# Transformer layer with convolution and attention branches and gated feed-forward block

A Trainium2 kernel in Tile, and a series of changes to it. Each change is traced through the code, then its result is given.

The kernel runs one layer over 2048 tokens in four chunks of 512: `stage_a` projects, `stage_taps` and `stage_tail` form the convolution branch, `stage_b` the attention, `stage_w` and `stage_ws` the output projection with its norms, and `stage_pre`, `stage_p1` and `stage_p2` the feed-forward block as seven-product block multiplications. Most fp32 operands are split into a high and a low part, and TensorE then forms three matmuls per product into PSUM while ScalarE, VectorE and GpSimd split, scale and add. Stages are Python generators: `run` steps a main one, adds its yields to `clk`, and pumps side lanes, each a first-in first-out list with its own rate. SBUF tiles share the slots that `BUFS` gives each tag, and DRAM tiles such as `hn_scr`, `w_tsum` and `lo_tsum` carry data between stages. A read is ordered behind the writes traced before it, so the order in which the lanes are traced decides what a load sees.

## The inputs

The reference program's inputs, by name, type and shape:

~~~text
x: float32 [1, 2048, 1024]
mix_pre_g: float32 [1024]
mix_post_g: float32 [1024]
ffn_pre_g: float32 [1024]
ffn_post_g: float32 [1024]
w_in: float32 [1024, 1792]
conv_dw: float32 [31, 512]
conv_dw_b: float32 [512]
conv_ln_g: float32 [512]
conv_ln_b: float32 [512]
w_conv_pw: float32 [512, 512]
attn_sinks: float32 [8]
rel_bias: float32 [32, 8]
w_out: float32 [1024, 1024]
w_gate: float32 [1024, 2816]
w_up: float32 [1024, 2816]
w_down: float32 [2816, 1024]
~~~

## The kernel

This version passes the check below. Parts that the changes do not touch are left out, as marked.

~~~python
import math
from contextlib import ExitStack, contextmanager
import numpy as np
import concourse.bacc as bacc
import concourse.bass as bass
import concourse.tile as tile
from concourse import bass_utils, mybir
from concourse._compat import with_exitstack
from concourse.masks import make_identity
F32 = mybir.dt.float32
F32R = mybir.dt.float32r
BF16 = mybir.dt.bfloat16
I8 = mybir.dt.int8
I32 = mybir.dt.int32
AF = mybir.ActivationFunctionType
ALU = mybir.AluOpType
PSUM = bass.MemoryType.PSUM
DRAM = bass.MemoryType.DRAM
S = 2048
D = 1024
DFF = 2816
P = 128
T = 512
NT = S // T
KC = D // P
NF = DFF // P
TAPS = 31
HALO = TAPS - 1
EPS = 1e-6
AHEAD_OF_ALL = 1 << 20
NEG = -1e30
@with_exitstack
def layer_kernel(ctx, tc, x, xT, cols, rows, sinks, relb, onehot, w_in, w_pw, w_out, w_gate, w_up, w_down, out):
    nc = tc.nc
    ctx.enter_context(nc.allow_non_contiguous_dma(reason="broadcast and skewed constant loads"))
    cst = ctx.enter_context(tc.tile_pool(name="cst", bufs=1))
    sb = ctx.enter_context(tc.tile_pool(name="sb", bufs=1))
    ps = ctx.enter_context(tc.tile_pool(name="ps", bufs=1, space=PSUM))
    dr = ctx.enter_context(tc.tile_pool(name="dr", bufs=1, space=DRAM))
    uid = [0]
    lab = ["X0"]
    def nm(s):
        uid[0] += 1
        return f"{s}@{lab[0]}_{uid[0]}"
    BUFS = dict(x=4, p=4, wx=1, gb=2, hl=8, ql=4, chl=5, mid=4, mb=2, fa=4, at=2, fc=3, glu=2, yt=1, raw=2, w=6, vd=2)
    def t_(tag, shape, dt=F32):
        return sb.tile(list(shape), dt, tag=tag, name=nm(tag), bufs=BUFS[tag])
    def f4(tag, shape=(P, D)):
        return t_(tag, shape)
    def f2(tag, shape=(P, T)):
        return t_(tag, shape)
    def hl(tag):
        return t_(tag, (P, 2, T), F32R)
    def sm(n, dt=F32):
        kind = "A" if lab[0][0] == "G" else lab[0][0]
        return sb.tile([P, 8], dt, tag="sm" + kind, name=nm("sm"), bufs={"C": 8, "W": 4}.get(kind, 16))[:, 0:n]
    def bank(tag, bufs):
        return ps.tile([P, T], F32, tag=tag, name=nm(tag), bufs=bufs)
    mm = lambda: bank("mm", 4)
    tr = lambda: bank("tr", 3)
    ct = lambda: bank("ct", 1)
    act = nc.scalar.activation
    paced = [False]
    pace = {"main": None, "tied": None}
    def dve(op):
        def emit(*args, **kw):
            r = op(*args, **kw)
            if not paced[0]:
                pace["main"] = r.ins
            elif pace["main"] is not None and pace["main"] is not pace["tied"]:
                tc.add_manual_dep(
# ... lines 72 to 85 left out
    def mat(*args, **kw):
        r = nc.tensor.matmul(*args, **kw)
        if not inlane[0]:
            lead_pe[0] = r
        return r
    @contextmanager
    def first_of_all():
        p0 = tc.cur_priority
        tc.cur_priority = p0 - AHEAD_OF_ALL
        yield
        tc.cur_priority = p0
    readers = [None] * 3
    def read_by(r):
        readers.append(r)
    def behind(r, others):
        for x in others:
            if x is not None:
                tc.add_manual_dep(
# ... lines 104 to 107 left out
                )
    def tied(r):
        if lead_pe[0] is not None and lead_pe[0] is not r:
            after_first(lead_pe[0], r)
        return r
    later = []
    def defer(n, emit):
        later.append([n, emit])
    def run_later():
        for item in later:
            item[0] -= 1
        while later and later[0][0] <= 0:
            later.pop(0)[1]()
    def split_w(raw, tag, low=None, made=False, on_pool=True):
        w = tag if not isinstance(tag, str) else hl(tag)
        if made:
            nc.sync.dma_start(w[:, 1].bitcast(F32), low)
        act(w[:, 0], raw, AF.Copy)
        if not made:
            (ptt if on_pool else vtt)(w[:, 1], raw, w[:, 0].bitcast(F32), ALU.subtract)
            if low is not None:
                (nc.gpsimd if on_pool or lab[0][0] == "W" else nc.sync).dma_start(low, w[:, 1].bitcast(F32))
        return w
    def weight(src, low, made, raw=None, on_pool=True):
        if raw is None:
            raw = t_("raw", (P, 2, T))
            nc.sync.dma_start(raw, src)
        return [split_w(raw[:, n], "w", low[n], made, on_pool) for n in range(2)]
    def kweight(u, made, raw=None):
        hs = weight(w_in[u].rearrange("p (a b) -> p a b", a=2), lo_in[u], made, raw, u < TAPS0)
        return [(hs[k // 4][:, 0, (k % 4) * P : (k % 4 + 1) * P], hs[k // 4][:, 1, (k % 4) * P : (k % 4 + 1) * P]) for k in range(KC)]
    def rsqrt(ssq, n, mean_over, beside_taps=True):
        v = sm(n)
        y = sm(n)
        t = sm(n)
        vts(v, ssq, 1.0 / mean_over, EPS, ALU.mult, ALU.add)
        vts(y.bitcast(I32), v.bitcast(I32), 1, None, ALU.logical_shift_right)
        vts(y.bitcast(I32), y.bitcast(I32), -1, 0x5F3759DF, ALU.mult, ALU.add)
        for _ in range(3):
            if beside_taps:
                ptt(t, y, y, ALU.mult)
                ptt(t, t, v, ALU.mult)
                nc.gpsimd.tensor_scalar(t, t, -0.5, 1.5, ALU.mult, ALU.add)
                ptt(y, t, y, ALU.mult)
            else:
                vtt(t, y, y, ALU.mult)
                stt(t, v, -0.5, t, ALU.mult, ALU.mult)
                stt(y, t, 1.5, y, ALU.add, ALU.mult)
        return y
# ... lines 157 to 166 left out
    def after_first(first, r):
        tc.add_manual_dep(
            r.ins,
            first.ins.name,
            mybir.DependencyInfo(mybir.DependencyClass.NoSync, mybir.DependencyReason.DATA),
            reason="order",
        )
    def three(o, pairs, first=True, last=True):
        n = 3 * len(pairs)
        i = 0
        for (sh, sl), (mh, ml) in pairs:
            for a, b in ((sh, mh), (sh, ml), (sl, mh)):
                mat(o, a, b, start=first and i == 0, stop=last and i == n - 1)
                i += 1
    lo_in = dr.tile([2 * KC - 2, 2, P, T], F32, name="lo_in")
    lo_out = dr.tile([2, KC, P, T], F32, name="lo_out")
    ident = cst.tile([P, P], F32, name="ident")
    make_identity(nc, ident)
    NCOL = cols.shape[1]
    colt = cst.tile([P, NCOL], F32, name="colt")
# ... lines 187 to 196 left out
    ones = cst.tile([P, 1], F32, name="ones")
# ... lines 198 to 206 left out
    lnh = cst.tile([P, 8], F32, name="lnh")
    vts(lnh, colt[:, 20:28], 0.5, None, ALU.mult)
    snk = cst.tile([P, 8], F32, name="snk")
    nc.sync.dma_start(snk, sinks.partition_broadcast(P))
    nsnk = cst.tile([P, 8], F32, name="nsnk")
    vts(nsnk, snk, -1.0, None, ALU.mult)
    mixT = dr.tile([KC, P, S], F32, name="mixT")
    h_scr = dr.tile([S, D], F32, name="h_scr")
    w_join = dr.tile([4, P, D], F32, name="w_join")
    neg = cst.tile([P, 1], F32, name="neg")
    nc.vector.memset(neg, NEG)
    upper = cst.tile([P, P], I8, name="upper")
# ... lines 219 to 222 left out
    kz = cst.tile([P, 2, P + T], F32R, name="kz")
    nc.gpsimd.memset(kz[:, :, 0:P].bitcast(F32), 0.0)
    junk = cst.tile([P, D], BF16, name="junk")
    vtok = cst.tile([P, 5, P], F32, name="vtok")
    glu_scr = dr.tile([4, P, S], F32, name="glu_scr")
    hn_scr = dr.tile([S, D], F32, name="hn_scr")
    y_scr = dr.tile([4, P, S], F32, name="y_scr")
# ... lines 230 to 253 left out
    def sum_squares(t, xs):
# ... lines 255 to 263 left out
        return acc
    def norm_x(t, xs, acc):
        lab[0] = f"A{t}"
        bank_of = mm if t else ct
# ... lines 268 to 300 left out
    def stage_a(t, hn, before_kv, hooks, post=None):
        L = f"A{t}"
# ... lines 303 to 313 left out
        def step(u):
            if u in hooks:
                hooks[u]()
            lab[0] = L
        def glu(c, og, oa):
            lab[0] = L
            th = f2("fa")
# ... lines 321 to 398 left out
    def stage_b(t):
        L = f"B{t}"
# ... lines 401 to 411 left out
                def score(j, n, a, k, g):
                    sl = slice(64 * g, 64 * g + 64)
                    return mat(os[g][:, j], q[2 * ip + j][sl, a, tok], kz[sl, k, win], start=n == 0, stop=n == 2)
# ... lines 415 to 485 left out
            def weigh(kb, g):
                sl = slice(64 * g, 64 * g + 64)
                return mat(o[sl], vtok[:, b + 1, sl] if kb else vd[:, sl], pt[g][:, kb], start=kb == kbs[0], stop=kb == kbs[-1])
# ... lines 489 to 507 left out
    def conv_in(t, c):
# ... lines 509 to 516 left out
        return g, y
    def turner(yt, ycs):
        def turn(c):
            b = ct()
            for s in range(4):
                nc.tensor.transpose(b[:, s * P : (s + 1) * P], ycs[c][:, s * P : (s + 1) * P], ident)
            act(yt[:, :, c * P : (c + 1) * P], b.rearrange("p (s c) -> p s c", c=P), AF.Copy)
        return turn
    def stage_taps(t):
        L = f"C{t}"
        for c in range(4):
            while f"g{t}{c}" not in started:
                yield None
            lab[0] = L
            g, y = conv_in(t, c)
            for j in range(1, TAPS):
                stt(y, g[:, j : j + T], dwh[:, c, j : j + 1], y, ALU.mult, ALU.add)
                yield 0.68
                lab[0] = L
            nc.sync.dma_start(y_scr[c, :, t * T : (t + 1) * T], y)
            yield 0.68
    def stage_tail(t):
        L = f"C{t}"
        lab[0] = L
        yt = t_("yt", (P, 4, 4 * P))
        ycs = []
        turn = turner(yt, ycs)
        for c in range(4):
            lab[0] = L
            y = f2("fc")
            nc.sync.dma_start(y, y_scr[c, :, t * T : (t + 1) * T])
            ycs.append(y)
            turn(c)
            yield 0.5
        yield from conv_tail(t, yt)
    def conv_tail(t, yt):
        L = f"C{t}"
# ... lines 554 to 579 left out
    def spare_tile():
        if not spare:
            spare.append(t_("mb", (P, 2, T)))
        return spare[0]
    def stage_join():
        lab[0] = "J0"
        srcs = [w_out[4 + k].rearrange("p (a b) -> p a b", a=2) for k in range(4)]
        srcs += [w_pw[2 * m : 2 * m + 2].rearrange("m p t -> p m t") for m in range(2)]
        raws = {}
        def load(i):
            if i < len(srcs):
                lab[0] = "J0"
                raws[i] = spare_tile() if i % 2 else f4("wx", (P, 2, T))
                nc.sync.dma_start(raws[i], srcs[i])
        load(0)
        load(1)
        yield JL
        right = []
        for k in range(4):
            for n in range(2):
                lab[0] = "J0"
                right.append(split_w(raws[k][:, n], "mid" if k < 2 else "chl", on_pool=False))
            yield JS
            load(k + 2)
            yield JS
        for mp in range(2):
            lab[0] = "J0"
            pair_ = t_("yt", (P, 2, 2, T), F32R)
            left = [split_w(raws[4 + mp][:, m], pair_[:, m], on_pool=False).rearrange("p a (k c) -> p a k c", c=P) for m in range(2)]
            yield 2
            for m in range(2):
                for n in range(2):
                    lab[0] = "J0"
                    o = ct()
                    three(o, [((left[m][:, 0, k], left[m][:, 1, k]), (right[2 * k + n][:, 0], right[2 * k + n][:, 1])) for k in range(4)])
                    z = f2("fa")
                    act(z, o, AF.Copy, scale=0.5)
                    nc.scalar.dma_start(w_join[2 * mp + m, :, n * T : (n + 1) * T], z)
                    yield 4
                    lab[0] = "J0"
    bias = []
    def stage_x():
        lab[0] = "X0"
        rel = cst.tile([32, 8], F32, name="rel")
# ... lines 624 to 630 left out
        b_scr = dr.tile([8, 2 * P], F32, name="b_scr")
# ... lines 632 to 650 left out
    def ss(s):
        return slice((s % 4) * P, (s % 4 + 1) * P)
    def block_half(acc, units, n, first, L, bank_of, s0=0):
        cs = slice(n * T, (n + 1) * T)
        for i in range(len(acc)):
# ... lines 656 to 663 left out
            yield 0.65 * len(units)
    def load_gb(row):
        gb = []
        for n in range(2):
            t = f2("gb")
            nc.sync.dma_start(t, rows[row, n * T : (n + 1) * T].partition_broadcast(P))
            gb.append(t)
        return gb
    def post_scale(acc, gb, r):
        for n in range(2):
            cs = slice(n * T, (n + 1) * T)
            tied(stt(acc[:, cs], acc[:, cs], r, gb[n], ALU.mult, ALU.mult))
    def stage_w(w, spill, G, atag, htag, mtag, bank_of, norm=None):
        L = f"W{w}"
        lab[0] = L
        acc = [f4(atag) for _ in range(4)]
        def acts(gi, ms=None):
            aa = []
            for m in ms or load(gi):
                a = hl(htag)
                act(a[:, 0], m, AF.Copy)
                vtt(a[:, 1], m, a[:, 0].bitcast(F32), ALU.subtract)
                aa.append([a])
            return aa
        stage = spare_tile() if w == 1 else None
        def load(gi):
            ms = []
            for c in range(G * gi, G * gi + G):
                ms.append(stage[:, c % 2] if w == 1 else f2(mtag))
                nc.sync.dma_start(ms[-1], mixT[c, :, w * T : (w + 1) * T])
            return ms
        first = load(0)
        gb = load_gb(0) if w > 1 else None
        if w != 1:
            yield 5.0 if w == 0 else 8.0
            lab[0] = L
        nxt = acts(0, first)
        for gi in range(KC // G):
            aa = nxt
            for n in range(2):
                lab[0] = L
                if n == 0 and gi + 1 < KC // G:
                    if w < 2 and G * gi + G == 4:
                        ld.until(f"C{w}")
                        lab[0] = L
                    rows_next = load(gi + 1)
                if n == 1 and gi + 1 < KC // G:
                    nxt = acts(gi + 1, rows_next)
                src = w_out[2 * gi : 2 * gi + 2] if gi < 2 else w_join[2 * gi - 4 : 2 * gi - 2]
                ws = weight(src[:, :, n * T : (n + 1) * T].rearrange("c p t -> p c t"),
                            lo_out[n, 2 * gi : 2 * gi + 2], w > 0, on_pool=False)
                yield from block_half(acc, list(zip(aa, ws)), n, gi == 0, L, bank_of)
        tail = norm_w(w, spill, acc, mtag, gb)
        if norm:
            norm(tail)
        else:
            yield from tail
    w_tsum = dr.tile([4, 4, P, T], F32, name="w_tsum")
    lo_tsum = dr.tile([4, 4, P, T], F32, name="lo_tsum")
    OWN = {0: (0, 0), 1: (1, 0), 6: (1, 1)}
    SUM = {2: 1, 3: 2, 4: 3, 5: 0}
    def stage_wsums():
        for k in range(4):
            lab[0] = "W9"
            t = f4("wx", (P, 2, T))
            nc.sync.dma_start(t, w_out[k].rearrange("p (a b) -> p a b", a=2))
            u = [f2("fc") for _ in range(2)]
            for n in range(2):
                nc.sync.dma_start(u[n], w_join[k, :, n * T : (n + 1) * T])
            yield 5
            (b11, b12), (b21, b22) = (t[:, 0], t[:, 1]), u
            for to, o, p_, q_ in ((0, b11, b12, b11), (2, b12, b22, b12), (1, b22, b22, b11), (3, b21, b21, b22)):
                lab[0] = "W9"
                vtt(o, p_, q_, ALU.subtract)
                nc.sync.dma_start(w_tsum[to, k], o)
                yield 1
    def stage_ws(w, norm=None):
        L = f"W{w}"
        lab[0] = L
        acc = [f4("mid") for _ in range(4)]
        def half(c, h):
            m = t_("chl", (P, 2, T))
            nc.sync.dma_start(
                m.rearrange("p a (b t) -> p (a b) t", b=2),
                mixT[4 * c : 4 * c + 4, :, w * T + 2 * P * h : w * T + 2 * P * (h + 1)].rearrange("c p t -> p c t"),
            )
            return m
        m11, m12, m21, m22 = (half(c, h) for h in range(2) for c in range(2))
        gb = load_gb(0)
        raws, wops, aops = {}, {}, {}
        def load(q):
            if q < 14:
                lab[0] = L
                i, kp = q // 2, q % 2
                ks = slice(2 * kp, 2 * kp + 2)
                if i in OWN:
                    c, n = OWN[i]
                    cs = slice(n * T, (n + 1) * T)
                    src, low = (w_join if c else w_out)[ks, :, cs], [lo_out[n, 4 * c + 2 * kp + m] for m in range(2)]
                else:
                    src, low = w_tsum[SUM[i], ks], [lo_tsum[SUM[i], 2 * kp + m] for m in range(2)]
                raw = t_("raw", (P, 2, T))
                nc.sync.dma_start(raw, src.rearrange("c p t -> p c t"))
                raws[q] = raw, low, i in OWN or w == 3
        def split(q):
            if q < 14:
                lab[0] = L
                raw, low, made = raws.pop(q)
                wops[q] = [split_w(raw[:, m], "w", low[m], made, False) for m in range(2)]
        def operand(i, m):
            lab[0] = L
            aops[i] = []
            for kp in range(2):
                a = split_f(m[:, kp], hl("ql"))
                lo(m[:, kp], a, False)
                aops[i].append(a)
        load(0)
# ... lines 781 to 786 left out
        load(2)
        s1 = t_("chl", (P, 2, T))
        vtt(s1, m21, m22, ALU.add)
        vtt(m21, m11, m21, ALU.subtract)
        vtt(m11, s1, m11, ALU.subtract)
        yield 1.0
        lab[0] = L
        operand(1, m12)
        vtt(m12, m12, m11, ALU.subtract)
        late = {1: m11, 2: m21, 3: m22, 4: s1, 5: m12}
        banks = [tr() for _ in range(2)]
        for i in range(7):
            for j in range(2):
                o = banks[j]
                for kp in range(2):
# ... lines 802 to 819 left out
                    if kp:
# ... lines 821 to 829 left out
                        elif i == 3:
                            vtt(c22, o, c12, ALU.subtract)
                        elif i == 4:
                            nc.vector.tensor_copy(c21, o)
# ... lines 834 to 838 left out
                    yield 1.3
        tail = norm_w(w, True, acc, "at", gb)
        if norm:
            norm(tail)
        else:
            yield from tail
    def norm_w(w, spill, acc, mtag, gb):
        L = f"W{w}"
        lab[0] = L
        gb = gb or load_gb(0)
        ssq = sm(4)
        for s in range(4):
            act(junk, acc[s], AF.Square, accum_out=ssq[:, s : s + 1])
            yield 0.5
            lab[0] = L
        r = rsqrt(ssq, 4, D, w < 3)
        yield 3
        lab[0] = L
        ssq2 = sm(4)
        for s in range(4):
            lab[0] = L
            post_scale(acc[s], gb, r[:, s : s + 1])
            r0 = w * T + s * P
            if s == (2 if mtag == "fa" else 0):
                xt = f4("wx")
                nc.sync.dma_start(xt, x[r0 : r0 + P])
                vtt(acc[s], xt, acc[s], ALU.add)
            else:
                for n in range(2):
                    cs = slice(n * T, (n + 1) * T)
                    xt = f2(mtag if s == 1 or w > 1 else "fa")
                    nc.sync.dma_start(xt, x[r0 : r0 + P, cs])
                    vtt(acc[s][:, cs], xt, acc[s][:, cs], ALU.add)
            nc.sync.dma_start(h_scr[r0 : r0 + P], acc[s])
            act(junk, acc[s], AF.Square, accum_out=ssq2[:, s : s + 1])
            yield 5.0
        lab[0] = L
        r2 = rsqrt(ssq2, 4, D, w < 3)
        yield 3
        lab[0] = L
        for s in range(4):
            act(acc[s], acc[s], AF.Copy, scale=r2[:, s : s + 1])
            if spill:
                r0 = w * T + s * P
                nc.scalar.dma_start(hn_scr[r0 : r0 + P], acc[s])
        yield 0.1
        hns[w] = acc
    hns = {}
    def load_cols(w, k, tag):
        t = f2(tag, (P, 4, P))
        nc.sync.dma_start(t, hn_scr[w * T : (w + 1) * T, k * P : (k + 1) * P].rearrange("(s p) c -> p s c", p=P))
        return t
    def split_f(x, w):
        act(w[:, 0], x, AF.Copy)
        return w
    def lo(x, w, on_pool):
        (ptt if on_pool else vtt)(w[:, 1], x, w[:, 0].bitcast(F32), ALU.subtract)
    OPTAG = {
        0: dict(B11=["x"] * 4, B21=["hl"] * 4, T1=["mid", "mid", "mb", "mb"], T2=["ql"] * 4, T3=["p"] * 4,
                T4=["yt", "yt", "mid", "mid"], B22=["hl"] * 4),
        2: dict(B11=["ql"] * 4, B21=["mid"] * 4, T1=["hl"] * 4, T2=["hl"] * 4, T3=["x"] * 4,
                T4=["yt", "yt", "mb", "mb"], B22=["p"] * 4),
    }
    COLTAG = {0: ["fc", "at", "fc", "at"], 2: ["fc", "at", "fc", "at"]}
    def turned(w, k, bank_of, tag):
        c = load_cols(w, k, tag)
        b = bank_of()
        for s in range(4):
            nc.tensor.transpose(b[:, s * P : (s + 1) * P], c[:, s], ident)
        return b
    def op_tile(ws, ops, n, k, spare):
        tag = OPTAG[ws[0]][n][k]
        if tag == "yt":
            if "yt" not in spare:
                spare["yt"] = t_("yt", (P, 2, 2, T), F32R)
            w = spare["yt"][:, k]
        else:
            w = hl(tag)
        ops.setdefault(n, []).append(w)
        return w
    def stage_h_plain(ws, ops, n, off):
        L = f"H{ws[0]}"
        for k in range(4):
            lab[0] = L
            b = turned(ws[0], k + off, tr if ws[0] else ct, COLTAG[ws[0]][k] if ws[0] else "fa")
            u = f2("gb")
            act(u, b, AF.Copy, scale=g_ffn[:, k + off : k + off + 1])
            nc.scalar.dma_start(hT[ws[0] // 2][k + off], u)
            o = op_tile(ws, ops, n, k, {})
            act(o[:, 0], u, AF.Copy)
            lo(u, o, False)
            yield 2.0
    def stage_h_sums(ws, ops):
        L = f"H{ws[0]}"
        spare = {}
        for k in range(4):
            lab[0] = L
            ct_ = COLTAG[ws[0]]
            g1, g2 = g_ffn[:, k : k + 1], g_ffn[:, k + 4 : k + 5]
            own = t_("chl", (P, 2, T))
            nc.sync.dma_start(own, hT[ws[0] // 2][k :: 4].rearrange("j p t -> p j t"))
            own = own[:, 0], own[:, 1]
            b12 = turned(ws[1], k, tr, ct_[2])
            b22 = turned(ws[1], k + 4, tr, ct_[3])
            r = t_("chl", (P, 2, T))
            t = t_("chl", (P, 2, T))
            act(r[:, 1], b12, AF.Copy, scale=g1)
            b = op_tile(ws, ops, "B22", k, spare)
            act(b[:, 0], b22, AF.Copy, scale=g2)
            yield 1.5
            lab[0] = L
            stt(r[:, 0], b12, g1, own[0], ALU.mult, ALU.subtract)
            stt(t[:, 0], b22, g2, r[:, 0], ALU.mult, ALU.subtract)
            stt(r[:, 1], b22, g2, r[:, 1], ALU.mult, ALU.subtract)
            stt(b[:, 1], b22, g2, b[:, 0].bitcast(F32), ALU.mult, ALU.subtract)
            vtt(t[:, 1], own[1], t[:, 0], ALU.subtract)
            yield 3
            for n, x in (("T1", r[:, 0]), ("T2", t[:, 0]), ("T3", r[:, 1]), ("T4", t[:, 1])):
                lab[0] = L
                o = op_tile(ws, ops, n, k, spare)
                act(o[:, 0], x, AF.Copy)
                lo(x, o, False)
                yield 0.8
    STEPS = [("A", "A11", "B11"), ("C", "S1", "T1"), ("B", "S2", "T2"), ("A", "A12", "B21"),
             ("B", "S3", "T3"), ("C", "S4", "B22"), ("B", "A22", "T4")]
    MATS = [(src, pr) for pr in range(NF // 2) for src in (w_gate, w_up)]
# ... lines 965 to 971 left out
    def stage_pre(ws, ops, mid, keep):
        PRE, two = PRES[ws[0]], TWO[ws[0]]
        L = f"F{ws[0]}"
# ... lines 975 to 978 left out
        def load(q):
            if q < len(seq) and q % 2 == 0:
                lab[0] = L
                m, half = seq[q]
                raw = t_("raw", (P, 2, T))
                for j in range(2):
                    src, pr = MATS[m + j]
                    nc.sync.dma_start(raw[:, j], src[2 * pr][:, half * T : (half + 1) * T])
                    raws[q + j] = raw[:, j]
        def stored(q):
            return q == len(seq) or q < len(seq) and seq[q][1] and seq[q][0] < two
        def fetch(q):
            if stored(q):
                lab[0] = L
                kept[q] = f2("gb")
                nc.sync.dma_start(kept[q], keep[seq[q][0] if q < len(seq) else 0])
        def split(q):
            if q < len(seq):
                lab[0] = L
                raw = raws.pop(q)
                wops[q] = split_f(raw, hl("w"))
                lo(raw, wops[q], False)
        def seed(q):
            if q < len(seq) and stored(q):
                lab[0] = L
                seeded[seq[q][0]] = mm()
                act(seeded[seq[q][0]], kept.pop(q), AF.Copy)
# ... lines 1006 to 1040 left out
    def stage_p1(ws, ops, mid, keep):
        PRE = PRES[ws[0]]
        L = f"F{ws[0]}"
        raws = {}
        todo = []
        for m in range(len(MATS)):
            st = [1, 2, 4, 5, 6] if m < PRE else list(range(7))
            todo += [(m, j, i, len(st)) for j, i in enumerate(st)]
        def loads(m):
            if m < len(MATS):
                lab[0] = L
                src, pr = MATS[m]
                r0 = t_("raw", (P, 2, T))
                nc.sync.dma_start(r0, src[2 * pr].rearrange("p (a b) -> p a b", a=2))
                r1 = t_("chl", (P, 2, T))
                nc.sync.dma_start(r1, src[2 * pr + 1].rearrange("p (a b) -> p a b", a=2))
                raws[m] = dict(A11=r0[:, 0], A12=r0[:, 1], A21=r1[:, 0], A22=r1[:, 1])
        def sums(m):
            if m < len(MATS):
                lab[0] = L
                r = raws[m]
                s12 = t_("chl", (P, 2, T))
                r["S1"], r["S2"] = s12[:, 0], s12[:, 1]
                vtt(r["S1"], r["A21"], r["A22"], ALU.add)
                vtt(r["S2"], r["S1"], r["A11"], ALU.subtract)
                s34 = t_("chl", (P, 2, T))
                r["S3"], r["S4"] = s34[:, 0], s34[:, 1]
                vtt(r["S3"], r["A11"], r["A21"], ALU.subtract)
                vtt(r["S4"], r["A12"], r["S2"], ALU.subtract)
        wops = {}
        kept = {}
        def split(q):
            if q < len(todo):
                m, j, i, n = todo[q]
                lab[0] = L
                wops[q] = split_f(raws[m][STEPS[i][1]], hl("w"))
                lo(raws[m][STEPS[i][1]], wops[q], ws[0] and i in POOL_LO)
        def fetch(m):
            if m < PRE:
                lab[0] = L
                kept[m] = f2("gb")
                nc.sync.dma_start(kept[m], keep[m])
        loads(0)
# ... lines 1084 to 1089 left out
        for q, (m, j, i, nst) in enumerate(todo):
# ... lines 1091 to 1115 left out
            if i == 0:
                bk["B"] = mm()
                act(bk["B"], o, AF.Copy)
            elif i == 1:
                y5 = f2("gb")
                act(y5, o, AF.Copy)
            elif i == 2:
                x2 = f2("at")
                act(x2, o, AF.Copy)
            else:
                v = {4: y5, 5: x2}.get(i, o)
                if v is not o:
                    vtt(v, v, o, ALU.add)
                if gate:
                    s = f2("fa")
                    act(s, v, AF.Silu)
                    sg[i] = s
                else:
                    s = sg.pop(i)
                    vtt(s, s, v, ALU.mult)
                    blocks[i] = s
                    if i in (3, 4, 6):
                        nc.sync.dma_start(mid[{3: 0, 4: 4, 6: 1}[i], pr], s)
                    if i == 5:
                        a11, a22, a21 = blocks[3], blocks[4], s
                        for to, o_, p_, op, q_ in ((5, a22, a21, ALU.add, a22), (3, a21, a11, ALU.subtract, a21),
                                                   (2, a11, a22, ALU.subtract, a11)):
                            (ptt if ws[0] else vtt)(o_, p_, q_, op)
                            defer(2, lambda a=mid[to, pr], o_=o_: tied(nc.sync.dma_start(a, o_)))
                    if i == 6:
                        (ptt if ws[0] else vtt)(s, s, blocks[3], ALU.subtract)
                        defer(2, lambda a=mid[6, pr], s=s: tied(nc.sync.dma_start(a, s)))
            if j == nst - 4:
                sums(m + 1)
            if j == 1:
                fetch(m + 1)
            if j == nst - 1:
# ... lines 1153 to 1156 left out
    def stage_tsums(td):
        L = "G0"
        for pr in range(NF // 2):
            lab[0] = L
            wx = f4("wx", (P, 2, T))
            b = [wx[:, 0], wx[:, 1], f2("fc"), f2("fc")]
            for i, (f, n) in enumerate(((0, 0), (0, 1), (1, 0), (1, 1))):
                tied(nc.sync.dma_start(b[i], w_down[2 * pr + f, :, n * T : (n + 1) * T]))
            yield 5
            b11, b12, b21, b22 = b
            for to, o, p_, q_ in ((0, b11, b12, b11), (2, b12, b22, b12), (1, b22, b22, b11), (3, b21, b21, b22)):
                lab[0] = L
                vtt(o, p_, q_, ALU.subtract)
                nc.sync.dma_start(td[to, pr], o)
                yield 1
    def finish(L, gb, jobs, pool=True):
        lab[0] = L
        n_ = len(jobs)
# ... lines 1175 to 1183 left out
        for j, (rows_, halves) in enumerate(jobs):
            ht = f4("wx" if L == "G0" else "mid")
            nc.sync.dma_start(ht, h_scr[rows_])
            for n in range(2):
                cs = slice(n * T, (n + 1) * T)
                stt(halves[n], halves[n], r[:, j : j + 1], ht[:, cs], ALU.mult, ALU.add)
                nc.sync.dma_start(out[rows_, cs], halves[n])
            yield 2.0
            lab[0] = L
    def stage_p2(ws, am, td, last=False):
        L = f"G{ws[0]}"
        lab[0] = L
        npr = NF // 2
        banks = [mm() for _ in range(4)]
        steps = [(ty, pr) for ty in range(7) for pr in range(npr)]
        rawa, rawb, opsd = {}, {}, {}
        def source(ty, pr):
            if ty in (0, 1, 6):
                n = ty == 6
                return w_down[2 * pr + (ty > 0), :, n * T : (n + 1) * T]
            return td[{2: 1, 3: 2, 4: 3, 5: 0}[ty], pr]
        def load(i):
            if i < len(steps):
                lab[0] = L
                ty, pr = steps[i]
                rawa[i] = f2("fc" if last else "at" if i < 2 else "fa")
                nc.sync.dma_start(rawa[i], am[ty, pr])
                if pr % 2 == 0:
                    rb = t_("raw" if last else "mb", (P, 2, T))
                    for j in range(min(2, npr - pr)):
                        nc.sync.dma_start(rb[:, j], source(ty, pr + j))
                        rawb[i + j] = rb[:, j]
        def split(i):
            if i < len(steps):
                lab[0] = L
                b = split_f(rawb[i], hl(("ql" if i >= len(steps) - 4 else "w") if last else "hl"))
                lo(rawb.pop(i), b, False)
                a = split_f(rawa[i], hl("hl"))
                lo(rawa.pop(i), a, False)
                opsd[i] = a, b
        def chain(i, b, start, stop):
            a, w = opsd[i]
            ah, al = a[:, 0, ss(b)], a[:, 1, ss(b)]
            for z, (p_, q_) in enumerate(((ah, w[:, 0]), (ah, w[:, 1]), (al, w[:, 0]))):
                mat(banks[b], p_, q_, start=start and z == 0, stop=stop and z == 2, skip_group_check=True)
        kept = {}
        def home(name, tag, b):
            if (name, b // 2) not in kept:
                kept[name, b // 2] = f4(tag, (P, 2, T))
            return kept[name, b // 2][:, b % 2]
        def copy(b, o, src):
            if b % 2:
                act(o, src, AF.Copy)
            else:
                nc.vector.tensor_copy(o, src)
        sse = sm(4) if last else None
        gbs = []
        def rows_of(b, odd):
            r0 = ws[odd] * T + b * P
            return slice(r0, r0 + P)
# ... lines 1244 to 1287 left out
        LAST = 6 if last else 0
# ... lines 1289 to 1331 left out
    clk = [0.0]
    def since(lane, name, dt):
        return name in lane.done and clk[0] >= lane.done[name] + dt
    class Lane:
# ... lines 1336 to 1343 left out
        def add(self, name, gen, needs=None):
            self.items.append((name, gen, needs))
        def pump(self, dt):
# ... lines 1347 to 1349 left out
            while self.items and self.credit > 0:
# ... lines 1351 to 1362 left out
                except StopIteration:
                    self.done[name] = clk[0]
                    self.items.pop(0)
                tc.cur_priority = p0
                paced[0] = False
                inlane[0] = False
        def until(self, name):
            while name not in self.done:
                assert self.items, name
                n, gen, needs = self.items[0]
                assert not needs or needs(), n
                was = inlane[0]
                inlane[0] = True
                for c in gen:
                    assert c is not None
                inlane[0] = was
                self.done[n] = clk[0]
                self.items.pop(0)
    RC0, RC1, RC2, RC3, RW0, RW, RB, LC = 0.7, 1.1, 0.4, 0.9, 1.7, 1.25, 0.8, 100
    TAPS0 = 6
    NWARM = 9
    FILL = (2, 2, 2, 2, 2, 1, 0, 0)
    CS = 10
    YC = 3
    YP = 1.5
    YL, YL2 = 12, 20
    RT = 0.36
    RP = 0.1
    NS = 12
    AHEAD = 3
    PRES = {0: 20, 2: 16}
    TWO = {0: 0, 2: 0}
    POOL_LO = (3, 6)
    PRE_S0, PRE_S2 = 22, 16
    H1, H2, H3, H4 = 0, 4, 7, 11
    NH = 24
    JL, JS = 10, 2
    lb = Lane(RB, 0)
    lc = Lane(RC0, LC)
    lw = Lane(RW0, 0)
    lf = Lane(1.2, 0)
    lh = Lane(1.2, 0)
    lt = Lane(RT, 0)
    ld = Lane(2.0, 0)
    lanes = [lb, lc, lw, ld, lf, lh, lt]
    lh.rates = {"N1": 1.2, "S0": 0.9, "H0": 1.2}
    lc.rates = {"T0": RC0, "T1": RC1, "T2": RC2, "T3": RP}
    lw.rates = {"W0": RW0, "C2": RW, "W2": RW, "C3": RW, "W3": RW}
    def run(gen):
        for c in gen:
            clk[0] += c
            for lane in lanes:
                lane.pump(c)
    def mark(gen, name):
        for c in gen:
            yield c
            started.add(name)
    lb.add("X", stage_x(), lambda: "x1" in started)
    lw.add("W0", stage_w(0, True, 2, "x", "hl", "fa", mm), lambda: "A3" in started and "J" in ld.done)
    TGA = [["hl"] * 8, ["mid"] * 4 + ["chl"] * 4, ["hl"] * 8, ["mid"] * 4 + ["hl"] * 4]
    xa = {}
    warm = mm()
    for _ in range(NWARM):
        mat(warm[:, 0:P], ident, ident, start=True, stop=True)
    hn_a = {0: split_x(0, x0, None, range(KC))}
    for t in range(NT):
        lc.add(f"T{t}", stage_taps(t))
    ld.add("J", stage_join(), lambda: "A2" in started)
    for t in range(2):
        ld.add(f"C{t}", stage_tail(t), lambda t=t: since(lc, f"T{t}", CS))
    for t in range(NT):
        hooks = {}
        if t + 1 < NT:
            def h1(t=t + 1):
                xa[t] = load_x(t)
            def h3(t=t + 1):
                xa[t][2] = next(xa[t][2])
            def h4(t=t + 1):
                hn_a[t] = split_x(t, xa[t][0], xa[t][2], range(4))
            def h5(t=t + 1):
                hn_a[t] += split_x(t, xa[t][0], xa[t][2], range(4, KC))
            def h0(t=t + 1):
                row_norms([t] if t == 1 else [2, 3], "p" if t == 1 else "hl")
            def h2(t=t + 1):
                xa[t] += [rn[t], norm_x(t, xa[t][0], rn[t])]
                next(xa[t][2])
# ... lines 1449 to 1452 left out
            else:
                hooks = {H1: h1, H2: h2, H3: h3, H4: h4}
        run(mark(stage_a(t, hn_a[t], (lambda: lb.until(f"B{t-1}")) if t else (lambda: None), hooks,
                         None if t else norm_x(0, x0, sum_squares(0, x0))), f"A{t}"))
        lb.add(f"B{t}", stage_b(t))
        if t == 2:
            hn_a[t + 1] += split_x(t + 1, xa[t + 1][0], xa[t + 1][2], range(4, KC))
    lw.until("W0")
    mids = [dr.tile([7, NF // 2, P, T], F32, name=f"mids{i}") for i in range(2)]
    hT = [dr.tile([KC, P, T], F32, name=f"hT{i}") for i in range(2)]
    td = dr.tile([4, NF // 2, P, T], F32, name="td")
    keeps = [dr.tile([PRES[2 * i], P, T], F32, name=f"keeps{i}") for i in range(2)]
    ws, ops = (0, 1), {}
    for n, off in (("B11", 0), ("B21", 4)):
        lh.add(n + ".0", stage_h_plain(ws, ops, n, off), lambda: since(lw, "W0", NH))
    run(stage_w(1, True, 2, "mid", "hl", "at", mm, norm=lambda g: lh.add("N1", g)))
    lc.hold = lambda: "S0" not in lh.done
    lh.add("S0", stage_h_sums(ws, ops), lambda: f"P0.{PRE_S0}" in started and "B3" in lb.done)
    lt.add("WS", stage_wsums())
    run(stage_pre(ws, ops, mids[0], keeps[0]))
    lt.add("TS", stage_tsums(td))
    run(stage_p1(ws, ops, mids[0], keeps[0]))
    lt.until("TS")
    lc.until("T2")
    lc.rates["T3"] = RC3
    ws, ops = (2, 3), {}
    lw.add("C2", stage_tail(2))
    lw.add("W2", stage_ws(2))
    lw.add("C3", stage_tail(3), lambda: since(lc, "T3", CS))
    lw.add("W3", stage_ws(3, norm=lambda g: lw.add("N3", g)))
    lw.add("B11.2", stage_h_plain(ws, ops, "B11", 0))
    run(stage_p2((0, 1), mids[0], td))
    lw.until("N3")
    lh.add("B21.2", stage_h_plain(ws, ops, "B21", 4), lambda: since(lw, "N3", NS))
    lh.add("S2", stage_h_sums(ws, ops), lambda: f"P2.{PRE_S2}" in started)
    run(stage_pre(ws, ops, mids[1], keeps[1]))
    lf.until("E0.3")
    run(stage_p1(ws, ops, mids[1], keeps[1]))
    run(stage_p2(ws, mids[1], td, True))
def _bucket_onehot():
    d = np.arange(P)
# ... lines 1494 to 1500 left out
def kernel(x, mix_pre_g, mix_post_g, ffn_pre_g, ffn_post_g, w_in, conv_dw, conv_dw_b,
           conv_ln_g, conv_ln_b, w_conv_pw, attn_sinks, rel_bias, w_out,
           w_gate, w_up, w_down):
    f = lambda a: np.asarray(a)
    cc = np.ascontiguousarray
    col = lambda a, n: f(a).reshape(n, P).T
    cols = cc(np.concatenate([
        col(mix_pre_g, 8), col(ffn_pre_g, 8), col(conv_dw_b, 4), col(conv_ln_g, 4), col(conv_ln_b, 4),
# ... lines 1509 to 1514 left out
    units += [512 + ar, 640 + ar]
    pair = lambda i: np.concatenate([64 * i + np.arange(64), 64 * (4 + i) + np.arange(64)])
    units += [pair(i) for i in range(4)]
    wi = f(w_in)[:, np.concatenate(units)]
    def kblocks(w):
        n = w.shape[1] // P
        return cc(w.reshape(-1, P, n, P).transpose(2, 1, 0, 3).reshape(n, P, -1))
    wo = f(w_out)[np.concatenate([pair(i) for i in range(4)] + [np.arange(512, 1024)])]
    wp = kblocks(f(w_conv_pw).T)
    args = [
# ... lines 1525 to 1530 left out
        ("onehot", _bucket_onehot()),
        ("w_in", kblocks(wi)),
        ("w_pw", cc(wp)),
        ("w_out", cc(wo.reshape(KC, P, D))),
        ("w_gate", kblocks(f(w_gate))),
        ("w_up", kblocks(f(w_up))),
        ("w_down", cc(f(w_down).reshape(NF, P, D))),
    ]
    nc = bacc.Bacc("TRN2", target_bir_lowering=False, num_devices=1)
    aps = [nc.dram_tensor(n, a.shape, F32, kind="ExternalInput").ap() for n, a in args]
    out = nc.dram_tensor("out", (S, D), F32, kind="ExternalOutput").ap()
    with tile.TileContext(nc, schedule_with_timeline_sim=True) as tc:
        layer_kernel(tc, *aps, out)
    nc.finalize()
    res = bass_utils.run_bass_kernel_spmd(nc, [dict(args)], core_ids=[0])
    return res.results[0]["out"].reshape(1, S, D)
~~~

## The check

Each version is built for the chip and then run in the instruction-level simulator with its race detector on. The run must end, and the outputs must be finite and agree with the reference within bounds. A version can fail by a data race (a PSUM bank conflict among them), a semaphore race, a deadlock, NaN or inf, wrong values, a read of memory that it has not written, or a refusal by the build. The simulator fills memory that was never written with NaN and refuses most reads of bytes that still belong to an earlier tile. Tile gives a tile its slot at its first write; tiles of one tag take their slots in the order in which the code first writes them, while other ready work may be reordered; a deadlock over slots is found when the kernel is built.

## Change 1, to the kernel above

~~~diff
--- before.py
+++ after.py
@@ -42,7 +42,7 @@
     def nm(s):
         uid[0] += 1
         return f"{s}@{lab[0]}_{uid[0]}"
-    BUFS = dict(x=4, p=4, wx=1, gb=2, hl=8, ql=4, chl=5, mid=4, mb=2, fa=4, at=2, fc=3, glu=2, yt=1, raw=2, w=6, vd=2)
+    BUFS = dict(x=4, p=4, wx=1, gb=2, hl=8, ql=4, chl=5, mid=4, mb=2, fa=4, at=2, fc=5, glu=2, yt=1, raw=2, w=6, vd=2, wz=2)
     def t_(tag, shape, dt=F32):
         return sb.tile(list(shape), dt, tag=tag, name=nm(tag), bufs=BUFS[tag])
     def f4(tag, shape=(P, D)):
@@ -725,22 +725,24 @@
     def stage_wsums():
         for k in range(4):
             lab[0] = "W9"
-            t = f4("wx", (P, 2, T))
-            nc.sync.dma_start(t, w_out[k].rearrange("p (a b) -> p a b", a=2))
-            u = [f2("fc") for _ in range(2)]
-            for n in range(2):
-                nc.sync.dma_start(u[n], w_join[k, :, n * T : (n + 1) * T])
+            t, u = f4("wz", (P, 2, T)), f4("wz", (P, 2, T))
+            for to, src in ((t, w_out[k]), (u, w_join[k])):
+                tied(nc.sync.dma_start(to, src.rearrange("p (a b) -> p a b", a=2)))
             yield 5
-            (b11, b12), (b21, b22) = (t[:, 0], t[:, 1]), u
+            b11, b12, b21, b22 = t[:, 0], t[:, 1], u[:, 0], u[:, 1]
             for to, o, p_, q_ in ((0, b11, b12, b11), (2, b12, b22, b12), (1, b22, b22, b11), (3, b21, b21, b22)):
                 lab[0] = "W9"
-                vtt(o, p_, q_, ALU.subtract)
-                nc.sync.dma_start(w_tsum[to, k], o)
+                ptt(o, p_, q_, ALU.subtract)
+                nc.gpsimd.dma_start(w_tsum[to, k], o)
                 yield 1
     def stage_ws(w, norm=None):
         L = f"W{w}"
         lab[0] = L
-        acc = [f4("mid") for _ in range(4)]
+        if w == 2:
+            acc = [f4("mid") for _ in range(4)]
+        else:
+            pair_ = t_("yt", (P, 4, 4 * P)).rearrange("p (a b) t -> p a (b t)", a=2)
+            acc = [f4("wz"), f4("wz"), pair_[:, 0], pair_[:, 1]]
         def half(c, h):
             m = t_("chl", (P, 2, T))
             nc.sync.dma_start(
@@ -877,11 +879,14 @@
         yield 3
         lab[0] = L
         for s in range(4):
-            act(acc[s], acc[s], AF.Copy, scale=r2[:, s : s + 1])
+            for n in range(2):
+                cs = slice(n * T, (n + 1) * T)
+                act(acc[s][:, cs], acc[s][:, cs], AF.Copy, scale=r2[:, s : s + 1])
             if spill:
                 r0 = w * T + s * P
                 nc.scalar.dma_start(hn_scr[r0 : r0 + P], acc[s])
-        yield 0.1
+            yield 0.8
+            lab[0] = L
         hns[w] = acc
     hns = {}
     def load_cols(w, k, tag):
@@ -1065,8 +1070,9 @@
                 vtt(r["S2"], r["S1"], r["A11"], ALU.subtract)
                 s34 = t_("chl", (P, 2, T))
                 r["S3"], r["S4"] = s34[:, 0], s34[:, 1]
-                vtt(r["S3"], r["A11"], r["A21"], ALU.subtract)
-                vtt(r["S4"], r["A12"], r["S2"], ALU.subtract)
+                tt = vtt if ws[0] else ptt
+                tt(r["S3"], r["A11"], r["A21"], ALU.subtract)
+                tt(r["S4"], r["A12"], r["S2"], ALU.subtract)
         wops = {}
         kept = {}
         def split(q):
@@ -1206,7 +1212,12 @@
             if i < len(steps):
                 lab[0] = L
                 ty, pr = steps[i]
-                rawa[i] = f2("fc" if last else "at" if i < 2 else "fa")
+                if i < 8 and not last:
+                    if i % 2 == 0:
+                        ra = f4("x", (P, 2, T))
+                        rawa[i], rawa[i + 1] = ra[:, 0], ra[:, 1]
+                else:
+                    rawa[i] = f2("fc" if last else "fa")
                 nc.sync.dma_start(rawa[i], am[ty, pr])
                 if pr % 2 == 0:
                     rb = t_("raw" if last else "mb", (P, 2, T))
@@ -1387,7 +1398,7 @@
     YP = 1.5
     YL, YL2 = 12, 20
     RT = 0.36
-    RP = 0.1
+    RP = 0.9
     NS = 12
     AHEAD = 3
     PRES = {0: 20, 2: 16}
@@ -1400,11 +1411,13 @@
     lb = Lane(RB, 0)
     lc = Lane(RC0, LC)
     lw = Lane(RW0, 0)
+    lk = Lane(2.0, 0)
     lf = Lane(1.2, 0)
     lh = Lane(1.2, 0)
     lt = Lane(RT, 0)
     ld = Lane(2.0, 0)
-    lanes = [lb, lc, lw, ld, lf, lh, lt]
+    lz = Lane(0.3, 0)
+    lanes = [lz, lb, lc, lk, lw, ld, lf, lh, lt]
     lh.rates = {"N1": 1.2, "S0": 0.9, "H0": 1.2}
     lc.rates = {"T0": RC0, "T1": RC1, "T2": RC2, "T3": RP}
     lw.rates = {"W0": RW0, "C2": RW, "W2": RW, "C3": RW, "W3": RW}
@@ -1468,22 +1481,23 @@
     run(stage_w(1, True, 2, "mid", "hl", "at", mm, norm=lambda g: lh.add("N1", g)))
     lc.hold = lambda: "S0" not in lh.done
     lh.add("S0", stage_h_sums(ws, ops), lambda: f"P0.{PRE_S0}" in started and "B3" in lb.done)
-    lt.add("WS", stage_wsums())
     run(stage_pre(ws, ops, mids[0], keeps[0]))
     lt.add("TS", stage_tsums(td))
+    lz.add("WS", stage_wsums())
     run(stage_p1(ws, ops, mids[0], keeps[0]))
     lt.until("TS")
+    lz.until("WS")
     lc.until("T2")
     lc.rates["T3"] = RC3
     ws, ops = (2, 3), {}
-    lw.add("C2", stage_tail(2))
-    lw.add("W2", stage_ws(2))
-    lw.add("C3", stage_tail(3), lambda: since(lc, "T3", CS))
-    lw.add("W3", stage_ws(3, norm=lambda g: lw.add("N3", g)))
+    lk.add("C2", stage_tail(2))
+    lk.add("C3", stage_tail(3), lambda: since(lc, "T3", CS))
+    lw.add("W2", stage_ws(2, norm=lambda g: lh.add("N2", g)), lambda: "C2" in lk.done)
+    lw.add("W3", stage_ws(3, norm=lambda g: lh.add("N3", g)), lambda: "C3" in lk.done)
     lw.add("B11.2", stage_h_plain(ws, ops, "B11", 0))
     run(stage_p2((0, 1), mids[0], td))
-    lw.until("N3")
-    lh.add("B21.2", stage_h_plain(ws, ops, "B21", 4), lambda: since(lw, "N3", NS))
+    lh.until("N3")
+    lh.add("B21.2", stage_h_plain(ws, ops, "B21", 4), lambda: since(lh, "N3", NS))
     lh.add("S2", stage_h_sums(ws, ops), lambda: f"P2.{PRE_S2}" in started)
     run(stage_pre(ws, ops, mids[1], keeps[1]))
     lf.until("E0.3")
@@ -1536,7 +1550,7 @@
         ("w_up", kblocks(f(w_up))),
         ("w_down", cc(f(w_down).reshape(NF, P, D))),
     ]
-    nc = bacc.Bacc("TRN2", target_bir_lowering=False, num_devices=1)
+    nc = bacc.Bacc("TRN2", target_bir_lowering=False, num_devices=1, dynamic_dma_scratch_size=2048)
     aps = [nc.dram_tensor(n, a.shape, F32, kind="ExternalInput").ap() for n, a in args]
     out = nc.dram_tensor("out", (S, D), F32, kind="ExternalOutput").ap()
     with tile.TileContext(nc, schedule_with_timeline_sim=True) as tc:
~~~

The change gives `stage_wsums`, the conv tails and the norms of `W2` and `W3` separate lanes, and moves `W3`'s accumulators to `wz` and `yt`. Two things are to be checked: whether `N2` has stored its `hn_scr` rows before `B11.2` loads them, and whether `W3` has put `N3` into `lh` by the time `lh.until("N3")` is called.

`W2` ends in `norm(tail)`, which puts `N2` into `lh`, while `lw` goes on to `W3` and then `B11.2`. `N2` yields 4 × 0.5 + 3 + 4 × 5.0 + 3 + 4 × 0.8 = 31.2; its fourth `hn_scr` store is traced at 30.4, reached after at most 33.8 clock units at 0.9, the rate that `S0` leaves in `lh`. `W3` yields 8.0, 1.0 and 28 × 1.3, 45.4, so at `RW` = 1.25 it takes 36.3 units. `B11.2`'s first `load_cols` follows all four stores in the trace and is ordered behind them.

`T3` has 4 × 31 yields of 0.68, 84.3 in all: even from its start, 93.7 units at `RC3` = 0.9. `CS` adds 10 and `W3` 36.3, 140 beside the short `C3` at `lk`'s 2.0. `stage_p2` issues 7 × 11 × 4 × 3 = 924 matmuls of 512 columns. The Trainium skill's page "TensorE: Matmul & The Clock Gate" gives 215.7 ns for one in a warm stream, so about 199 units pass if the yields of `stage_p2`, left out here, are on the scale of `block_half`'s 0.65 per unit. `W3` ends inside that run, `N3` is in `lh`, and `assert self.items, name` holds.

Verdict: it passes the check.

Result: the version passed the check.

## Change 2, on top of change 1

~~~diff
--- before.py
+++ after.py
@@ -134,7 +134,7 @@
             nc.sync.dma_start(raw, src)
         return [split_w(raw[:, n], "w", low[n], made, on_pool) for n in range(2)]
     def kweight(u, made, raw=None):
-        hs = weight(w_in[u].rearrange("p (a b) -> p a b", a=2), lo_in[u], made, raw, u < TAPS0)
+        hs = weight(w_in[u].rearrange("p (a b) -> p a b", a=2), lo_in[u], made, raw, False)
         return [(hs[k // 4][:, 0, (k % 4) * P : (k % 4 + 1) * P], hs[k // 4][:, 1, (k % 4) * P : (k % 4 + 1) * P]) for k in range(KC)]
     def rsqrt(ssq, n, mean_over, beside_taps=True):
         v = sm(n)
@@ -732,7 +732,7 @@
             b11, b12, b21, b22 = t[:, 0], t[:, 1], u[:, 0], u[:, 1]
             for to, o, p_, q_ in ((0, b11, b12, b11), (2, b12, b22, b12), (1, b22, b22, b11), (3, b21, b21, b22)):
                 lab[0] = "W9"
-                ptt(o, p_, q_, ALU.subtract)
+                vtt(o, p_, q_, ALU.subtract)
                 nc.gpsimd.dma_start(w_tsum[to, k], o)
                 yield 1
     def stage_ws(w, norm=None):
@@ -854,7 +854,7 @@
             yield 0.5
             lab[0] = L
         r = rsqrt(ssq, 4, D, w < 3)
-        yield 3
+        yield 9
         lab[0] = L
         ssq2 = sm(4)
         for s in range(4):
@@ -868,7 +868,7 @@
             else:
                 for n in range(2):
                     cs = slice(n * T, (n + 1) * T)
-                    xt = f2(mtag if s == 1 or w > 1 else "fa")
+                    xt = f2(mtag if s == 1 or w > 1 else "fc" if w else "fa")
                     nc.sync.dma_start(xt, x[r0 : r0 + P, cs])
                     vtt(acc[s][:, cs], xt, acc[s][:, cs], ALU.add)
             nc.sync.dma_start(h_scr[r0 : r0 + P], acc[s])
@@ -876,7 +876,7 @@
             yield 5.0
         lab[0] = L
         r2 = rsqrt(ssq2, 4, D, w < 3)
-        yield 3
+        yield 9
         lab[0] = L
         for s in range(4):
             for n in range(2):
@@ -1070,7 +1070,7 @@
                 vtt(r["S2"], r["S1"], r["A11"], ALU.subtract)
                 s34 = t_("chl", (P, 2, T))
                 r["S3"], r["S4"] = s34[:, 0], s34[:, 1]
-                tt = vtt if ws[0] else ptt
+                tt = vtt
                 tt(r["S3"], r["A11"], r["A21"], ALU.subtract)
                 tt(r["S4"], r["A12"], r["S2"], ALU.subtract)
         wops = {}
@@ -1146,10 +1146,10 @@
                         a11, a22, a21 = blocks[3], blocks[4], s
                         for to, o_, p_, op, q_ in ((5, a22, a21, ALU.add, a22), (3, a21, a11, ALU.subtract, a21),
                                                    (2, a11, a22, ALU.subtract, a11)):
-                            (ptt if ws[0] else vtt)(o_, p_, q_, op)
+                            vtt(o_, p_, q_, op)
                             defer(2, lambda a=mid[to, pr], o_=o_: tied(nc.sync.dma_start(a, o_)))
                     if i == 6:
-                        (ptt if ws[0] else vtt)(s, s, blocks[3], ALU.subtract)
+                        vtt(s, s, blocks[3], ALU.subtract)
                         defer(2, lambda a=mid[6, pr], s=s: tied(nc.sync.dma_start(a, s)))
             if j == nst - 4:
                 sums(m + 1)
@@ -1398,12 +1398,12 @@
     YP = 1.5
     YL, YL2 = 12, 20
     RT = 0.36
-    RP = 0.9
+    RP = 0.36
     NS = 12
     AHEAD = 3
     PRES = {0: 20, 2: 16}
     TWO = {0: 0, 2: 0}
-    POOL_LO = (3, 6)
+    POOL_LO = ()
     PRE_S0, PRE_S2 = 22, 16
     H1, H2, H3, H4 = 0, 4, 7, 11
     NH = 24
@@ -1481,9 +1481,9 @@
     run(stage_w(1, True, 2, "mid", "hl", "at", mm, norm=lambda g: lh.add("N1", g)))
     lc.hold = lambda: "S0" not in lh.done
     lh.add("S0", stage_h_sums(ws, ops), lambda: f"P0.{PRE_S0}" in started and "B3" in lb.done)
+    lz.add("WS", stage_wsums())
     run(stage_pre(ws, ops, mids[0], keeps[0]))
     lt.add("TS", stage_tsums(td))
-    lz.add("WS", stage_wsums())
     run(stage_p1(ws, ops, mids[0], keeps[0]))
     lt.until("TS")
     lz.until("WS")
@@ -1494,7 +1494,7 @@
     lk.add("C3", stage_tail(3), lambda: since(lc, "T3", CS))
     lw.add("W2", stage_ws(2, norm=lambda g: lh.add("N2", g)), lambda: "C2" in lk.done)
     lw.add("W3", stage_ws(3, norm=lambda g: lh.add("N3", g)), lambda: "C3" in lk.done)
-    lw.add("B11.2", stage_h_plain(ws, ops, "B11", 0))
+    lw.add("B11.2", stage_h_plain(ws, ops, "B11", 0), lambda: "N2" in lh.done)
     run(stage_p2((0, 1), mids[0], td))
     lh.until("N3")
     lh.add("B21.2", stage_h_plain(ws, ops, "B21", 4), lambda: since(lh, "N3", NS))
~~~

The change moves several elementwise operations from Pool to Vector, starts `stage_wsums` earlier, retags four of `N1`'s loads in `norm_w`, and makes `B11.2` wait for `N2`. Two things are to be checked: whether the `fc` slots `N1` writes can be released beside the tag's other users, and whether `B11.2` has filled `ops["B11"]` before the second `stage_pre` reads it.

`fc` has five slots. `C0` and `C1` write twelve tiles each, four freed by the transposes of `turn` and eight by the `stt` or the `mixT` store of `conv_tail`, and `ld.until(f"C{w}")` inside `stage_w(1)` finishes tracing both before `N1` exists. `N1` writes four, two halves for `s` = 2 and 3, each read only by the `vtt` after it, whose `post_scale` reads `acc`, `gb` and `r`. `S0` follows `N1` in the same lane, `TS` is added after `stage_pre`, and `stage_wsums` uses `wz`. None of these holders needs a later `fc` tile to finish, so of the five slots those that they hold pass on in trace order.

`N2` yields 2 + 9 + 20 + 9 + 3.2 = 43.2, at most 48 clock units from the end of `W2` at the 0.9 that `S0` leaves in `lh`, and `"N2" in lh.done` puts its `hn_scr` stores ahead of `B11.2`'s loads. `T3` takes at most 84.3 / 0.9 = 93.7 units of `stage_p2`; `CS` adds 10, `W3` 36.3 and `B11.2` 4 × 2.0 / 1.25 = 6.4, giving 146.4 beside `C3`. The 924 matmuls of `stage_p2`, 512 columns at 0.216 each, span about 199. All four tiles are in `ops["B11"]` before the second `stage_pre`.

Verdict: it passes the check.

Result: the version passed the check.

## Change 3, on top of change 2

~~~diff
--- before.py
+++ after.py
@@ -1494,7 +1494,7 @@
     lk.add("C3", stage_tail(3), lambda: since(lc, "T3", CS))
     lw.add("W2", stage_ws(2, norm=lambda g: lh.add("N2", g)), lambda: "C2" in lk.done)
     lw.add("W3", stage_ws(3, norm=lambda g: lh.add("N3", g)), lambda: "C3" in lk.done)
-    lw.add("B11.2", stage_h_plain(ws, ops, "B11", 0), lambda: "N2" in lh.done)
+    lw.add("B11.2", stage_h_plain(ws, ops, "B11", 0))
     run(stage_p2((0, 1), mids[0], td))
     lh.until("N3")
     lh.add("B21.2", stage_h_plain(ws, ops, "B21", 4), lambda: since(lh, "N3", NS))
~~~

The change removes the condition that `N2` be in `lh.done` before `B11.2` starts in `lw`. Two things are to be checked: whether the `gb` and `at` slots that `B11.2` writes can be released given where `N2` and `N3` are traced, and whether the `hn_scr` rows `B11.2` loads are stored by `N2` earlier in the trace.

`gb` has two slots. `W2` and `W3` each fill both through `load_gb(0)`, and the four `u` tiles of `B11.2` come after them. The pairs are freed by the last `post_scale` of `N2` and of `N3`, which reads `acc`, `gb` and `r` and is tied to a matmul of `stage_p2`; that matmul reads no tile of `B11.2`. The norms' `at` tiles are freed by the `vtt` after each load, those of `B11.2` by transposes. Both tags drain.

`N2` enters `lh` as `W2` ends. Before its first `hn_scr` store it yields 4 × 0.5 + 9 + 4 × 5.0 + 9 = 40, which is 44.4 clock units at the 0.9 that `S0` leaves in `lh`, or 37.8 with the 6.0 of credit that the idle lane has saved. `W3` yields 8.0, 1.0 and 28 × 1.3, 45.4, which is 36.3 units at 1.25. `T3` has advanced at `RP` = 0.36 in the part of `stage_p1` left after `T2` and at 0.9 since; with `C3` done by the end of `W2`, `W3` follows `W2` directly.

`B11.2` follows `W3`. Its `load_cols` of rows 1024 to 1535 is traced ahead of every store to them and gets no edge to a later one, so it reads 512 × 128 unwritten elements as NaN.

Verdict: it produces NaN or inf.

Result: the version produced NaN or inf.

~~~text
NonfiniteError: hn_scr_114 has 65536 nan elements, 100%
~~~

## Change 4, on top of change 1

~~~diff
--- before.py
+++ after.py
@@ -735,23 +735,25 @@
                 ptt(o, p_, q_, ALU.subtract)
                 nc.gpsimd.dma_start(w_tsum[to, k], o)
                 yield 1
+    WTAG = {0: ("x", "hl", "fa"), 1: ("mid", "hl", "at"), 2: ("mid", "ql", "at"), 3: ("mid", "ql", "at")}
     def stage_ws(w, norm=None):
         L = f"W{w}"
         lab[0] = L
-        if w == 2:
-            acc = [f4("mid") for _ in range(4)]
-        else:
-            pair_ = t_("yt", (P, 4, 4 * P)).rearrange("p (a b) t -> p a (b t)", a=2)
-            acc = [f4("wz"), f4("wz"), pair_[:, 0], pair_[:, 1]]
+        atag, htag, mtag = WTAG[w]
+        acc = [f4(atag) for _ in range(4)]
+        ms = [t_("chl", (P, 2, T)) for _ in range(2 if w == 1 else 4)]
+        if w == 1:
+            pair_ = t_("yt", (P, 2, 2, T))
+            ms = [pair_[:, 0], pair_[:, 1], ms[0], ms[1]]
         def half(c, h):
-            m = t_("chl", (P, 2, T))
+            m = ms[2 * h + c]
             nc.sync.dma_start(
                 m.rearrange("p a (b t) -> p (a b) t", b=2),
                 mixT[4 * c : 4 * c + 4, :, w * T + 2 * P * h : w * T + 2 * P * (h + 1)].rearrange("c p t -> p c t"),
             )
             return m
         m11, m12, m21, m22 = (half(c, h) for h in range(2) for c in range(2))
-        gb = load_gb(0)
+        gb = load_gb(0) if w > 1 else None
         raws, wops, aops = {}, {}, {}
         def load(q):
             if q < 14:
@@ -766,7 +768,7 @@
                     src, low = w_tsum[SUM[i], ks], [lo_tsum[SUM[i], 2 * kp + m] for m in range(2)]
                 raw = t_("raw", (P, 2, T))
                 nc.sync.dma_start(raw, src.rearrange("c p t -> p c t"))
-                raws[q] = raw, low, i in OWN or w == 3
+                raws[q] = raw, low, w > 0
         def split(q):
             if q < 14:
                 lab[0] = L
~~~

The change takes `stage_ws`'s accumulator tag from a `WTAG` table, allocates its `mixT` tiles up front, and sets the `made` flag to `w > 0`. Two things are to be checked: whether `W3`'s accumulators can take the `mid` slots that `W2`'s hold until `N2` is done with them, and whether `lo_tsum` is written before `stage_ws(2)` loads it.

`WTAG[2]` and `WTAG[3]` both name `mid`, with four slots, and a tile takes its slot at its first write, which for `acc` comes after products. `W2`'s four are freed by the scaling `act` and the `hn_scr` store in `N2`. `N2` reads `W2`'s `acc` and its `gb` pair, and its `post_scale` is tied to matmuls of `stage_p2`; none of these waits for `W3`, whose own `gb` pair queues behind `W2`'s. `W3` waits for `N2` in one direction, and the slots pass.

`split_w` stores a low part only under `if not made:`, through `dma_start(low, w[:, 1].bitcast(F32))`. `lo_tsum` reaches it only from `stage_ws`, which is called with `w` = 2 and 3. `raws[q] = raw, low, w > 0` makes `made` true for all 14 entries of both, so nothing writes `lo_tsum`; the version it starts from left it false for `W2`'s sums.

`lo_out` is filled by `stage_w(0)`, so steps 0 and 1 load written data. Step `i` = 2, `q` = 4, runs `nc.sync.dma_start(w[:, 1].bitcast(F32), low)` from `lo_tsum[1, 0]`: 128 × 512 unwritten elements, NaN.

Verdict: it produces NaN or inf.

Result: the version produced NaN or inf.

~~~text
NonfiniteError: lo_tsum_117 has 65536 nan elements, 100%
~~~
